# Two-block token model: attention, retention, gated FFNs and Hyena long convolution

A Trainium2 kernel in Tile, and a series of changes to it. Each change is traced through the code, then its result is given.

The kernel runs two blocks over 512 tokens; most matrix products go through `mm3`, which takes each operand already split into a float32r `hi` and `lo` and sums three TensorE products in PSUM. Most of their weights pass through `wload`: a DMA into one of four `raw` slots, then, by default, `split` into one of four `hi` and four `lo` slots. PSUM is divided into two two-bank `pa` tiles, three `pb` tiles and one `pg` tile, which together are the eight banks of 2 KiB per partition that the Trainium skill's PSUM page gives. The generator `mod_round` computes the modulation vectors: it keeps one `pg` tile through eight `k` steps and evacuates it in a ninth, and `fill` calls spread these steps through the other work. Tile's slots and tracked dependencies order everything, and a slot returns only when every access to its tile is done.

## The inputs

The reference program's inputs, by name, type and shape:

~~~text
x: float32 [1, 512, 1024]
c: float32 [1, 1024]
ctx: float32 [1, 256, 1024]
c_ctx: float32 [1024]
w_mod: float32 [1, 1024, 6144]
b_mod: float32 [1, 6144]
g_pre_mix: float32 [1, 1024]
g_post_mix: float32 [1, 1024]
g_pre_ffn: float32 [1, 1024]
g_post_ffn: float32 [1, 1024]
w_in: float32 [1, 1024, 2816]
q_norm_g: float32 [1, 64]
k_norm_g: float32 [1, 64]
ret_decay_fwd: float32 [1, 8]
ret_decay_bwd: float32 [1, 8]
w_out: float32 [1, 1024, 1024]
w_ffn_in: float32 [1, 1024, 5632]
w_ffn_out: float32 [1, 2816, 1024]
c_2: float32 [1, 1024]
ctx_2: float32 [1, 256, 1024]
c_ctx_2: float32 [1024]
mod_w_2: float32 [1, 1024, 6144]
mod_b_2: float32 [1, 6144]
norm_g_2: float32 [1, 2, 1024]
final_g_2: float32 [1024]
hy_w_in_2: float32 [1, 1024, 3072]
hy_b_in_2: float32 [1, 3072]
hy_sc_w_2: float32 [1, 3, 3072]
hy_sc_b_2: float32 [1, 3072]
hy_f_w1_2: float32 [1, 33, 64]
hy_f_b1_2: float32 [1, 64]
hy_f_w2_2: float32 [1, 64, 64]
hy_f_b2_2: float32 [1, 64]
hy_f_w3_2: float32 [1, 64, 64]
hy_f_b3_2: float32 [1, 64]
hy_f_wout_2: float32 [1, 64, 2048]
hy_freq_2: float32 [1, 64]
hy_bias_2: float32 [1, 1024]
hy_w_out_2: float32 [1, 1024, 1024]
hy_b_out_2: float32 [1, 1024]
ml_w_in_2: float32 [0, 1024, 4096]
ml_conv_w_2: float32 [0, 3, 2048]
ml_conv_b_2: float32 [0, 2048]
ml_wq_2: float32 [0, 512, 4, 4]
ml_wk_2: float32 [0, 512, 4, 4]
ml_wv_2: float32 [0, 512, 4, 4]
ml_w_gate_2: float32 [0, 6144, 16]
ml_b_gate_2: float32 [0, 16]
ml_norm_w_2: float32 [0, 2048]
ml_skip_2: float32 [0, 2048]
ml_w_down_2: float32 [0, 2048, 1024]
ffn_w_up_2: float32 [1, 1024, 5632]
ffn_conv_w_2: float32 [1, 3, 3, 2816]
ffn_conv_b_2: float32 [1, 2816]
ffn_w_down_2: float32 [1, 2816, 1024]
~~~

## The kernel

This version passes the check below. Parts that the changes do not touch are left out, as marked.

~~~python
import math
from contextlib import ExitStack
import numpy as np
import concourse.bass as bass
from concourse import mybir
from concourse.masks import make_identity
F32 = mybir.dt.float32
F32R = mybir.dt.float32r
AF = mybir.ActivationFunctionType
ALU = mybir.AluOpType
AX = mybir.AxisListType
PSUM = bass.MemoryType.PSUM
DRAM = bass.MemoryType.DRAM
D = 1024
N = 512
NCTX = 256
KD = 8
FH = 2816
EPS = 1e-6
C1 = 6.28125
C2 = 2.0 * math.pi - C1
MAGIC = 12582912.0
PI_LO = 3.1415925
NT4 = 28
FA = lambda i: 1
NEND = 99
NT2 = 12
PARTS1 = ((0, 6), (6, 11))
PARTS2 = ((0, 6), (6, 11))
def build(ctx, tc, d):
    nc = tc.nc
    V, A, G, PE = nc.vector, nc.scalar, nc.gpsimd, nc.tensor
    uid = [0]
    def nm(s):
        uid[0] += 1
        return f"{s}_{uid[0]}"
    const = ctx.enter_context(tc.tile_pool(name="const", bufs=1))
    tmp = ctx.enter_context(tc.tile_pool(name="tmp", bufs=2))
    dram = ctx.enter_context(tc.tile_pool(name="dram", bufs=1, space=DRAM))
    psp = ctx.enter_context(tc.tile_pool(name="psp", bufs=2, space=PSUM))
    def t4(shape, dt=F32):
        return tmp.tile(shape, dt, tag="t4", name=nm("t4"), bufs=NT4)
    def t2(shape, dt=F32):
        return tmp.tile(shape, dt, tag="t2", name=nm("t2"), bufs=NT2)
    def sm(shape, dt=F32):
        return tmp.tile(shape, dt, tag="sm", name=nm("sm"), bufs=12)
    def pa2():
        return psp.tile([128, 2, 512], F32, tag="pa", name=nm("pa"), bufs=2)
    def pb():
        return psp.tile([128, 512], F32, tag="pb", name=nm("pb"), bufs=3)
    def pg():
        return psp.tile([128, 512], F32, tag="pg", name=nm("pg"), bufs=1)
    def f(ap):
        return ap.bitcast(F32)
    def split(hi, lo, src):
        A.activation(hi, src, AF.Copy)
        V.tensor_tensor(lo, src, f(hi), op=ALU.subtract)
    def wload(view, shape, own=True):
        raw = tmp.tile(shape, F32, tag="raw", name=nm("raw"), bufs=4)
        nc.sync.dma_start(out=raw, in_=view)
        if own:
            hi = tmp.tile(shape, F32R, tag="hi", name=nm("hi"), bufs=4)
            lo = tmp.tile(shape, F32R, tag="lo", name=nm("lo"), bufs=4)
        else:
            hi, lo = t4(shape, F32R), t4(shape, F32R)
        split(hi, lo, raw)
        return hi, lo
    def mm3(ps, pairs, start=True, stop=True):
        ops = ([(a, c) for a, b, c, e in pairs] + [(a, e) for a, b, c, e in pairs]
               + [(b, c) for a, b, c, e in pairs])
        for i, (l, r) in enumerate(ops):
            PE.matmul(ps, l, r, start=start and i == 0, stop=stop and i == len(ops) - 1)
    def bcl(a, n):
        return a.rearrange("p (m o) -> p m o", o=1).to_broadcast([a.shape[0], a.shape[1], n])
    def hchunks(n):
        his, los = [], []
        for _ in range(n):
            a = t4([128, 2, 512], F32R)
            his.append(a[:, 0])
            los.append(a[:, 1])
        return his, los
    ident = const.tile([128, 128], F32, name="ident")
    make_identity(nc, ident)
    mhalf = const.tile([128, 8], F32, name="mhalf")
    G.memset(mhalf, -0.5)
    def rstd(out, ms):
        G.tensor_scalar(out, ms, 1.0, EPS, op0=ALU.mult, op1=ALU.add)
        G.tensor_tensor(out, out, mhalf[:, :out.shape[-1]], op=ALU.pow)
    tabs = {}
    def load_tabs(i0, i1):
        raws = {}
        for i in range(i0, i1):
            raws[i] = t2([128, 4, 128])
            nc.sync.dma_start(out=raws[i], in_=d["k_tab"][:, 4 * i:4 * i + 4])
        return raws
    def split_tabs(raws):
        for i, raw in raws.items():
            hl = t4([128, 2, 4, 128], F32R)
            split(hl[:, 0], hl[:, 1], raw)
            tabs[i] = hl
    def tb(i):
        return tabs[i // 4][:, 0, i % 4], tabs[i // 4][:, 1, i % 4]
    def load_tok(src, eng=None):
        t = t4([128, 1024])
        (eng or nc.sync).dma_start(out=t, in_=src)
        return t
    vrows = t2([128, 4, 128])
    nc.sync.dma_start(out=vrows, in_=d["p_rows"].rearrange("(b p) e -> p b e", p=128))
    cols = const.tile([128, 512], F32, name="cols")
# ... lines 110 to 113 left out
    def col(key, i=0, w=1):
        return cols[:, _ROWS[key] + i:_ROWS[key] + i + w]
# ... lines 116 to 118 left out
    sel12 = const.tile([12, 12, 32], F32, name="sel12")
    V.tensor_copy(sel12, ident[:12, :12].rearrange("p (a o) -> p a o", o=1).to_broadcast([12, 12, 32]))
    selr = const.tile([128, 4, 128], F32, name="selr")
    V.tensor_copy(selr, ident[:, 0:128:32].rearrange("p (a o) -> p a o", o=1).to_broadcast([128, 4, 128]))
    cm = const.tile([128, 2, 8, 32], F32, name="cm")
    V.memset(cm, 0.0)
    csl = const.tile([128, 24], F32, name="csl")
# ... lines 126 to 129 left out
    modc = const.tile([128, 2, 48], F32, name="modc")
    modcc = const.tile([128, 16], F32, name="modcc")
    mrow = {}
    def mod_round(blk, r):
        w = d["w_mod"] if blk == 0 else d["mod_w_2"]
        br = t2([12, 512])
        nc.sync.dma_start(out=br, in_=d["b_mod"] if blk == 0 else d["mod_b_2"])
        ps = pg()
        for k in range(8):
            raws = []
            for h in range(2):
                if blk + r == 0 and k >= 6:
                    raw = t4([128, 1024])
                else:
                    tag = ("raw", "hi", "lo")[k % 3] if blk + r == 0 else "raw"
                    raw = tmp.tile([128, 1024], F32, tag=tag, name=nm("raw"), bufs=4)
                nc.sync.dma_start(out=raw, in_=w[128 * k:128 * k + 128, 2048 * r + 1024 * h:2048 * r + 1024 * h + 1024])
                raws.append(raw)
            for g in range(4):
                PE.matmul(ps[32 * g:32 * g + 32], cm[:, blk, k], raws[g // 2][:, 512 * (g % 2):512 * (g % 2) + 512],
                          start=k == 0, stop=False, tile_position=(0, 32 * g))
            yield
        for g in range(4):
            PE.matmul(ps[32 * g:32 * g + 32], sel12[:, 4 * r + g], br, start=False, stop=True,
                      tile_position=(0, 32 * g))
        ms = t2([128, 512]) if r == 0 else tmp.tile([128, 512], F32, tag="ms", name=nm("ms"), bufs=4)
        V.tensor_copy(ms, ps)
        pt = pg()
        for q in range(4):
            PE.transpose(pt[:, 128 * q:128 * q + 128], ms[:, 128 * q:128 * q + 128], ident)
        src = pt.rearrange("p (q g e) -> p g q e", q=4, g=4)
        V.tensor_copy(modc[:, blk, 16 * r:16 * r + 16].rearrange("p (g q) -> p g q", g=4), src[:, :, :, 0])
        if blk == 0 and r == 0:
            V.tensor_copy(modcc.rearrange("p (g q) -> p g q", g=4), src[:, :, :, 1])
        if r > 0:
            mrow[blk, r] = ms
        yield
    def make_gate(blk, r, g0, gpost):
        dst = t4([128, 1024])
        for h in range(2):
            pg = pb()
            PE.matmul(pg, selr[:, g0 + h], mrow[blk, r], start=True, stop=True)
            o = slice(512 * h, 512 * h + 512)
            if gpost is None:
                A.activation(dst[:, o], pg, AF.Copy)
            else:
                V.tensor_tensor(dst[:, o], pg, gpost[:, o], op=ALU.mult)
        return dst
    scol = const.tile([128, 5, 8], F32, name="scol")
    def make_scale(i, sc, gk, g0=0):
        V.scalar_tensor_tensor(scol[:, i], sc, 1.0, col(gk, g0, 8), op0=ALU.add, op1=ALU.mult)
    wor = []
    def load_wor(ch2):
        t = t4([128, 2, 512])
        for h in range(2):
            src = d["hy_f_wout_2"].rearrange("k (w n) -> k w n", w=2)[:, :, 512 * ch2:512 * ch2 + 512]
            nc.sync.dma_start(out=t[64 * h:64 * h + 64], in_=src)
        wor.append(t)
    first = mod_round(0, 0)
    next(first)
    load_wor(0)
    negt = const.tile([128, 4], F32, name="negt")
    nc.sync.dma_start(out=negt, in_=d["k_negt"])
    delta = t4([128, 1024])
    nc.sync.dma_start(out=delta, in_=d["k_delta"].partition_broadcast(128))
    next(first)
    raws = load_tabs(0, 3)
    for _ in range(6):
        next(first)
    tok_in = {}
    for name, n in (("ctx", 2), ("x", 4)):
# ... lines 201 to 203 left out
    fbt = fpar[:, 192:196]
    hcur = None
    for l in range(3):
        ps = pb()[:, 0:256]
        for h in range(2):
            p = slice(64 * h, 64 * h + 64)
            if l == 0:
                q = slice(64 * h, 64 * h + 33)
                PE.matmul(ps[p], fpar[q, 0:64], fpar[q, 196 + 256 * h:452 + 256 * h], start=True, stop=True,
                          tile_position=(64 * h, 64 * h))
            else:
                PE.matmul(ps[p], fpar[p, 64 * l:64 * l + 64], hcur[p], start=True, stop=True,
                          tile_position=(64 * h, 64 * h))
# ... lines 217 to 219 left out
        V.tensor_scalar(kq, u, 1.0 / (2.0 * math.pi), MAGIC, op0=ALU.mult, op1=ALU.add)
        V.tensor_scalar(kq, kq, MAGIC, None, op0=ALU.subtract)
        for cst in (C1, C2):
            V.scalar_tensor_tensor(u, kq, -cst, u, op0=ALU.mult, op1=ALU.add)
# ... lines 224 to 234 left out
    kspec = dram.tile([128, 4, 4, 2, 256], F32, name="kspec")
    ones = const.tile([128, 32], F32, name="ones")
    V.memset(ones, 1.0)
    FC = [0, 1, 2, 3]
    FCN = {2: 4, 3: 5}
    FS = [6, 7, 8, 9]
    FSN = {2: 10, 3: 11}
    def fwd_terms(part, name):
        base, neg = (FC, FCN) if part == 0 else (FS, FSN)
        r0 = 0 if name[0] == "P" else 1
        r1 = r0 + 2
        return [(base[r0], r0), (neg[r1] if name[1:] else base[r1], r1)]
    sinv = const.tile([128, 8], F32, name="sinv")
    f_ab, f_in = {}, {}
    def filter_in(q):
        wo = t4([128, 2, 2, 256], F32R)
        split(wo[:, 0], wo[:, 1], wor[q // 2][:, :, 256 * (q % 2):256 * (q % 2) + 256])
        win_ = t4([128, 4, 256])
        for r in range(4):
            A.activation(win_[:, r], delta[:, 256 * q:256 * q + 256], AF.Exp, scale=negt[:, r:r + 1])
        f_in[q] = wo, win_
# ... lines 256 to 289 left out
    def filter_dft(q):
        ab = f_ab.pop(q)
        kb = [t4([128, 2, 2, 256]) for _ in range(2)]
        def tr(ps, part, tpart, name):
            mm3(ps, [(tb(ti)[0], tb(ti)[1], ab[r][:, 0, part], ab[r][:, 1, part]) for ti, r in fwd_terms(tpart, name)])
        for i, (pn_, qn_) in enumerate((("P", "Q"), ("P'", "Q'"))):
            ps = pa2()
            for part in range(2):
                o = slice(256 * part, 256 * part + 256)
                tr(ps[:, 0, o], part, part, pn_)
                tr(ps[:, 1, o], part, part if i == 0 else 1 - part, qn_)
            qs_ = t2([128, 512])
            if i == 0:
                A.activation(qs_, ps[:, 1], AF.Copy)
            else:
                A.activation(qs_[:, 0:256], ps[:, 1, 0:256], AF.Copy)
                A.activation(qs_[:, 256:512], ps[:, 1, 256:512], AF.Copy, scale=-1.0)
            for n, op in enumerate((ALU.add, ALU.subtract)):
                V.tensor_tensor(kb[n][:, i].rearrange("p a e -> p (a e)"), ps[:, 0], qs_, op=op)
        for n in range(2):
            nc.sync.dma_start(out=kspec[:, q, 2 * n:2 * n + 2], in_=kb[n])
    for _ in first:
        pass
    make_scale(0, modc[:, 0, 8:16], "g_pre_mix")
    make_scale(1, modcc[:, 8:16], "g_pre_mix")
    def fillers():
        yield from mod_round(0, 1)
        yield from mod_round(0, 2)
        make_scale(2, modc[:, 0, 32:40], "g_pre_ffn")
        for r in range(3):
            yield from mod_round(1, r)
        make_scale(3, modc[:, 1, 8:16], "norm_g", 0)
        make_scale(4, modc[:, 1, 32:40], "norm_g", 8)
        yield
    filler = fillers()
    def fill(n=1):
        for _ in range(n):
            next(filler, None)
    class NormT:
        def __init__(self, scale, bias, hi, lo):
            self.scale, self.bias, self.hi, self.lo, self.xh = scale, bias, hi, lo, {}
        def tile(self, t, src, keep=True):
            ss = sm([128, 2])
            xn = t4([128, 1024]) if keep else src
            junk = tmp.tile([128, 1024], F32, tag="junk", name=nm("junk"), bufs=1)
            A.activation(junk, src, AF.Square, scale=1.0 / 32, accum_out=ss[:, 0:1])
            rstd(ss[:, 1:2], ss[:, 0:1])
            V.tensor_scalar(xn, src, ss[:, 1:2], None, op0=ALU.mult)
            self.xh[t] = xn
        def pair(self, t):
            scale, bias = self.scale, self.bias
            o = slice(128 * (t - 1), 128 * (t - 1) + 256)
            for c0 in range(0, 8, 2):
                ps = pb()
                for c in range(c0, c0 + 2):
                    for u in range(2):
                        p0 = 256 * (c - c0) + 128 * u
                        PE.transpose(ps[:, p0:p0 + 128], self.xh[t - 1 + u][:, 128 * c:128 * c + 128], ident)
                hf = t2([128, 512])
                for c in range(c0, c0 + 2):
                    pc = ps[:, 256 * (c - c0):256 * (c - c0) + 256]
                    hc = hf[:, 256 * (c - c0):256 * (c - c0) + 256]
                    A.activation(self.hi[c][:, o], pc, AF.Identity, bias=bias[:, c:c + 1], scale=scale[:, c:c + 1])
                    V.tensor_scalar(hc, pc, scale[:, c:c + 1], bias[:, c:c + 1], op0=ALU.mult, op1=ALU.add)
                    eng = G if c0 % 4 == 2 else V
                    eng.tensor_tensor(self.lo[c][:, o], hc, f(self.hi[c][:, o]), op=ALU.subtract)
    c_hi, c_lo = [], []
# ... lines 357 to 370 left out
    for t in range(2):
        ntc.tile(t, tok_in["ctx", t], keep=False)
    h_hi, h_lo = hchunks(8)
    nt = NormT(scol[:, 0], modc[:, 0, 0:8], h_hi, h_lo)
    for t in range(4):
        nt.tile(t, tok_in["x", t], keep=False)
# ... lines 377 to 381 left out
    pbc = const.tile([128, 144], F32, name="pbc")
# ... lines 383 to 389 left out
    rpos = const.tile([128, 4], F32, name="rpos")
    nc.sync.dma_start(out=rpos, in_=d["k_rpos"])
    lg = const.tile([128, 2, 8], F32, name="lg")
    A.activation(lg, pbc[:, 128:144].rearrange("p (a e) -> p a e", a=2), AF.Exp)
    V.tensor_scalar(lg, lg, -1.0, None, op0=ALU.mult)
    qdec = const.tile([128, 8, 2], F32, name="qdec")
    kdec = const.tile([128, 8, 2], F32, name="kdec")
    for i in range(2):
        A.activation(qdec[:, :, i], lg[:, i], AF.Exp, scale=rpos[:, i:i + 1])
        A.activation(kdec[:, :, i], lg[:, i], AF.Exp, scale=rpos[:, 2 + i:3 + i])
    V.tensor_scalar(kdec, kdec, 0.125, None, op0=ALU.mult)
    cdec = const.tile([128, 8], F32, name="cdec")
    for i in range(2):
# ... lines 403 to 414 left out
    def proj(c0, w, toks):
        out = {}
        big = [pa2(), pa2()]
        for t in toks:
            out[t] = pb() if t in ("c0", "c1") else big[t // 2][:, t % 2]
        ks = 1024 // w
        for k0 in range(0, 8, ks):
            wh, wl = wload(win[:, k0:k0 + ks, c0:c0 + w], [128, ks, w])
            for t in toks:
                xh, xl, u = (c_hi, c_lo, int(t[1])) if t in ("c0", "c1") else (h_hi, h_lo, t)
                s = slice(128 * u, 128 * u + 128)
                mm3(out[t][:, :w], [(xh[k0 + k][:, s], xl[k0 + k][:, s], wh[:, k], wl[:, k]) for k in range(ks)],
                    start=k0 == 0, stop=k0 + ks == 8)
        return out
    def rope_apply(out, src, cosb, sinb, nh):
        s3 = src.rearrange("p (h e) -> p h e", h=nh)
        bc = lambda a: a.rearrange("p (o e) -> p o e", o=1).to_broadcast([128, nh, 64])
        a = t2([128, nh, 64])
        b = t2([128, nh, 64])
        V.tensor_tensor(a, s3, bc(cosb), op=ALU.mult)
        V.tensor_tensor(b, s3, bc(sinb), op=ALU.mult)
        G.tensor_tensor(out[:, :, 0:32], a[:, :, 0:32], b[:, :, 32:64], op=ALU.subtract)
        G.tensor_tensor(out[:, :, 32:64], b[:, :, 0:32], a[:, :, 32:64], op=ALU.add)
    def T4(dst, src_of, eng=None):
        pt = pb()
        for c in range(4):
            PE.transpose(pt[:, 128 * c:128 * c + 128], src_of(c), ident)
        A.activation(dst, pt.rearrange("p (c e) -> p c e", c=4), AF.Copy)
    ALLT = ["c0", "c1", 0, 1, 2, 3]
    vr = [t4([128, 2, 512]) for _ in range(2)]
    vrc = t4([128, 2, 512])
    vch = lambda k: vrc[:, int(k[1])] if k in ("c0", "c1") else vr[k // 2][:, k % 2]
    pv = proj(1792, 512, ALLT)
    for t in ALLT:
        A.activation(vch(t), pv[t], AF.Copy)
    kT = [t4([128, 4, 256]) for _ in range(2)]
    st = [t4([128, 2, 512]) for _ in range(2)]
    stn = lambda n: st[n // 2][:, n % 2]
    pk = proj(1280, 512, ["c0", "c1", 0, 3, 1, 2])
    kfb = {}
    cur = [None]
    def state_step(s, cf, cb):
        ps = pb()
# ... lines 458 to 468 left out
        if s < 4:
# ... lines 470 to 472 left out
            A.activation(stn(4 - s)[64:128], cur[0][64:128], AF.Copy)
        else:
            V.tensor_tensor(stn(3)[0:64], dec[0:64], ps[0:64], op=ALU.add)
            V.tensor_tensor(stn(0)[64:128], dec[64:128], ps[64:128], op=ALU.add)
    for ta, tb_, steps in (("c0", "c1", (0, 1)), (0, 3, (2,)), (1, 2, (3, 4))):
        for t in (ta, tb_):
            ps = pk[t]
            kfb[t] = t4([128, 8, 2, 64])
            if t in ("c0", "c1"):
                for i in range(2):
                    V.tensor_tensor(kfb[t][:, :, i], ps.rearrange("p (h e) -> p h e", h=8), bcl(kdec[:, :, i], 64), op=ALU.mult)
            else:
                kn = t2([128, 8, 64])
                rope_apply(kn, ps, rope[:, 0, t], rope[:, 1, t], 8)
                for i in range(2):
                    G.tensor_tensor(kfb[t][:, :, i], kn, bcl(kdec[:, :, i], 64), op=ALU.mult)
                T4(kT[t // 2][:, :, 128 * (t % 2):128 * (t % 2) + 128],
                   lambda c: kn[:, 2 * c:2 * c + 2].rearrange("p h e -> p (h e)"))
        for i, s in enumerate(steps):
            state_step(s, ta if i == 0 else tb_, tb_ if i == 0 else ta)
    pq = proj(768, 512, [0, 1, 2, 3])
    qn, qT, qfT = {}, {}, {}
    for t in range(4):
        qn_ = t2([128, 8, 64])
        rope_apply(qn_, pq[t], rope[:, 0, t], rope[:, 1, t], 8)
        qT[t] = t2([128, 4, 128])
        T4(qT[t], lambda c: qn_[:, 2 * c:2 * c + 2].rearrange("p h e -> p (h e)"))
        qfb = t4([128, 8, 2, 64])
        for i in range(2):
            G.tensor_tensor(qfb[:, :, i], qn_, bcl(qdec[:, :, i], 64), op=ALU.mult)
        qfT[t] = t4([128, 8, 128])
        for hh in range(2):
            T4(qfT[t][:, 4 * hh:4 * hh + 4], lambda c: qfb[:, 4 * hh + c].rearrange("p i e -> p (i e)"))
    rhl = [t4([128, 2, 4, 128], F32R) for _ in range(4)]
    r_hi = [lambda t, c=c: rhl[t][:, 0, c] for c in range(4)]
    r_lo = [lambda t, c=c: rhl[t][:, 1, c] for c in range(4)]
    pg_ = proj(2304, 512, [0, 1, 2, 3])
    sgate = [t4([128, 2, 512]) for _ in range(2)]
# ... lines 511 to 513 left out
    def r_score(t):
        am = t4([128, 8, 128])
        for hh in range(2):
            pt = pb()
            for c in range(4):
                p0 = 64 * hh
                PE.matmul(pt[:, 128 * c:128 * c + 128], kT[t // 2][p0:p0 + 64, c, 128 * (t % 2):128 * (t % 2) + 128],
                          qT[t][p0:p0 + 64, c], start=True, stop=True)
            V.tensor_tensor(am[:, hh:8:2], pt.rearrange("p (c e) -> p c e", c=4), mask[:, hh:8:2], op=ALU.mult)
        ams[t] = am
    def r_out(t):
        po = pb()
        for h in range(8):
            s = slice(64 * h, 64 * h + 64)
            PE.matmul(po[:, s], ams[t][:, h], vr[t // 2][:, t % 2, s], start=True, stop=False)
            PE.matmul(po[:, s], qfT[t][:, h], stn(t)[:, s], start=False, stop=True)
        o3 = po.rearrange("p (h e) -> p h e", h=8)
        mu = sm([128, 3, 8])
        V.tensor_reduce(mu[:, 0], o3, axis=AX.X, op=ALU.add)
        V.tensor_scalar(mu[:, 0], mu[:, 0], 1.0 / 64, None, op0=ALU.mult)
        oc = t2([128, 8, 64])
        V.tensor_tensor(oc, o3, bcl(mu[:, 0], 64), op=ALU.subtract)
        sq = t2([128, 8, 64])
        A.activation(sq, oc, AF.Square, scale=0.125)
        V.tensor_reduce(mu[:, 1], sq, axis=AX.X, op=ALU.add)
        rstd(mu[:, 2], mu[:, 1])
        sg = sgate[t // 2][:, t % 2]
        G.tensor_tensor(oc, oc, bcl(mu[:, 2], 64), op=ALU.mult)
        V.tensor_tensor(sg, sg, oc.rearrange("p h e -> p (h e)"), op=ALU.mult)
    def r_trans(t):
        sg = sgate[t // 2][:, t % 2]
        pt = pb()
        for c in range(4):
            PE.transpose(pt[:, 128 * c:128 * c + 128], sg[:, 128 * c:128 * c + 128], ident)
        hl = rhl[t]
        p3 = pt.rearrange("p (c e) -> p c e", c=4)
        A.activation(hl[:, 0], p3, AF.Copy)
        V.tensor_tensor(hl[:, 1], p3, f(hl[:, 0]), op=ALU.subtract)
# ... lines 552 to 554 left out
    def akv(t):
# ... lines 556 to 562 left out
        if t < 2:
            V.tensor_tensor(kn, ps[:, 0:128].rearrange("p (h e) -> p h e", h=2),
                            qkg[:, 1].rearrange("p (o e) -> p o e", o=1).to_broadcast([128, 2, 64]), op=ALU.mult)
        else:
            rope_apply(kn, ps[:, 0:128], ropeg[:, 1, 0, t - 2], ropeg[:, 1, 1, t - 2], 2)
        kf = t2([128, 2, 64])
# ... lines 569 to 574 left out
        for g in range(2):
            for l in range(2):
                o = 256 * g + 128 * l
                PE.transpose(pt[:, o:o + 128], f(kk[:, g, l]).rearrange("p i e -> p (i e)"), ident)
        for g in range(2):
            A.activation(akT[g][t // 3][:, :, 128 * (t % 3):128 * (t % 3) + 128],
                         pt[:, 256 * g:256 * g + 256].rearrange("p (l e) -> p l e", l=2), AF.Copy)
        vps = ps[:, 128:256].rearrange("p (h e) -> p h e", h=2)
        va = av[t // 3][:, t % 3]
        A.activation(va[:, :, 0:64], vps, AF.Copy)
        V.tensor_tensor(va[:, :, 64:128], vps, f(va[:, :, 0:64]), op=ALU.subtract)
    r_score(0)
    r_out(0)
    r_score(1)
    for t in range(6):
        akv(t)
        if t == 1:
            r_out(1)
            r_score(2)
        if t == 3:
            r_trans(0)
            r_out(2)
            r_score(3)
        fill()
    aqT = [t4([128, 2, 512], F32R) for _ in range(4)]
    paq = proj(0, 512, [0, 1, 2, 3])
    def aq(t):
        ps = paq[t]
        ss = sm([128, 2, 8])
        sq = t2([128, 512])
        A.activation(sq, ps, AF.Square, scale=0.125)
        V.tensor_reduce(ss[:, 0], sq.rearrange("p (h e) -> p h e", h=8), axis=AX.X, op=ALU.add)
        rstd(ss[:, 1], ss[:, 0])
        qn_ = t2([128, 8, 64])
        rope_apply(qn_, ps, ropeg[:, 0, 0, t], ropeg[:, 0, 1, t], 8)
        qf = t2([128, 8, 64])
        V.tensor_tensor(qf, qn_, bcl(ss[:, 1], 64), op=ALU.mult)
        qs = t4([128, 8, 128], F32R)
        A.activation(qs[:, :, 0:64], qf, AF.Copy)
        V.tensor_tensor(qs[:, :, 64:128], qf, f(qs[:, :, 0:64]), op=ALU.subtract)
        for hh in range(2):
            pt = pb()
            for c in range(4):
                PE.transpose(pt[:, 128 * c:128 * c + 128], f(qs[:, 4 * hh + c]), ident)
            for c2 in range(2):
                A.activation(aqT[2 * hh + c2][:, :, 128 * t:128 * t + 128],
                             pt[:, 256 * c2:256 * c2 + 256].rearrange("p (c e) -> p c e", c=2), AF.Copy)
# ... lines 622 to 629 left out
    def rowvec(key):
        t = t4([128, 1024])
        nc.sync.dma_start(out=t, in_=d[key].partition_broadcast(128))
        return t
# ... lines 634 to 637 left out
    def a_score(h, qh, u):
# ... lines 639 to 645 left out
        V.tensor_reduce(mx[:, 0:1], s2[:, :, 0:384], axis=AX.XY, op=ALU.max)
        V.tensor_scalar(mx[:, 1:2], mx[:, 0:1], -0.125, None, op0=ALU.mult)
        pn = t4([128, 2, 384])
        A.activation(pn, s2[:, :, 0:384], AF.Exp, bias=mx[:, 1:2], scale=0.125, accum_out=mx[:, 2:3])
# ... lines 650 to 652 left out
    def a_trans(h, qh, u):
        if u == 0:
            pTs[h, qh] = [[t4([128, 3, 256], F32R) for _ in range(2)] for _ in range(2)]
        pT = pTs[h, qh]
        pn = pns.pop((h, qh, u))
        for kh in range(2):
            pt = pb()
            for c in range(3):
                PE.transpose(pt[:, 128 * c:128 * c + 128], pn[:, kh, 128 * c:128 * c + 128], ident)
            p3 = pt[:, :384].rearrange("p (c e) -> p c e", c=3)
            o = slice(128 * u, 128 * u + 128)
            A.activation(pT[kh][0][:, :, o], p3, AF.Copy)
            V.tensor_tensor(pT[kh][1][:, :, o], p3, f(pT[kh][0][:, :, o]), op=ALU.subtract)
    def a_out(h, qh):
        pT = pTs.pop((h, qh))
        if h % 2 == 0 and qh == 0:
            att[h // 2] = t2([128, 512])
        po = pb()[:, 0:256]
        n = 0
        for i in range(2):
            for kc in range(6):
                PE.matmul(po, av[kc // 3][:, kc % 3, h // 4], pT[kc // 3][i][:, kc % 3], start=n == 0, stop=n == 11)
                n += 1
        lo = t2([64, 256])
        A.activation(lo, po[64:128], AF.Copy)
        V.tensor_tensor(att[h // 2][64 * (h % 2):64 * (h % 2) + 64, 256 * qh:256 * qh + 256], po[0:64], lo, op=ALU.add)
        if h % 2 == 1 and qh == 1:
            split(m_hi[h // 2], m_lo[h // 2], att.pop(h // 2))
    LAG = 2
    for i in range(len(steps) + LAG + 1):
        if i < len(steps):
            a_score(*steps[i])
        if 0 <= i - LAG < len(steps):
            a_trans(*steps[i - LAG])
        if i - LAG - 1 >= 0 and steps[i - LAG - 1][2] == 1:
            a_out(*steps[i - LAG - 1][:2])
        fill(FA(i))
    fill(NEND)
    def at(a, t):
        return a(t) if callable(a) else a[:, 128 * t:128 * t + 128]
    def out_mm(ps, w, hi, lo, k0, t, nk):
        mm3(ps, [(at(hi[k0 + k], t), at(lo[k0 + k], t), w[0][:, k], w[1][:, k]) for k in range(2)],
            start=k0 == 0, stop=k0 + 2 == nk)
    def out_load(view, k, hf):
        return wload(view[:, k:k + 2, 512 * hf:512 * hf + 512], [128, 2, 512])
    def out_part(view, hi, lo, nk, n0, finish):
        for hf in range(2):
            big = pa2()
            po = [big[:, 0], big[:, 1]]
            if hf == 0:
                big = pa2()
                po += [big[:, 0], big[:, 1]]
            else:
                po += [pb(), pb()]
            for k0 in range(0, nk, 2):
                w = out_load(view, n0 + k0, hf)
                for t in range(4):
                    out_mm(po[t], w, hi, lo, k0, t, nk)
                if k0 % 4 == 2:
                    fill()
            for t in range(4):
                finish(t, hf, po[t])
    def out_last(view, hi, lo, nk, n0, finish):
        po = [[pb(), pb()], [pb(), pg()]]
        for p in range(2):
            if p == 1:
                for t in range(2):
                    big = pa2()
                    po.append([big[:, 0], big[:, 1]])
            for k0 in range(0, nk, 2):
                ws = [out_load(view, n0 + k0, hf) for hf in range(2)]
                for t in (2 * p, 2 * p + 1):
                    for hf in range(2):
                        out_mm(po[t][hf], ws[hf], hi, lo, k0, t, nk)
                if p == 1 and k0 in (0, 2):
                    finish(k0 // 2, po[k0 // 2])
        for t in (2, 3):
            finish(t, po[t])
    gate = make_gate(0, 1, 0, rowvec("g_post_mix"))
    xt = [load_tok(d["x"][128 * t:128 * t + 128]) for t in range(4)]
    f_hi, f_lo = hchunks(8)
    nt0 = NormT(scol[:, 2], modc[:, 0, 24:32], f_hi, f_lo)
    xsave = dram.tile([512, 1024], F32, name="xsave")
    def finish(t, po):
        ss = sm([128, 4])
        for h in range(2):
            junk = t2([128, 512])
            A.activation(junk, po[h], AF.Square, scale=1.0 / 32, accum_out=ss[:, h:h + 1])
        V.tensor_scalar(ss[:, 2:3], ss[:, 0:1], ss[:, 1:2], EPS, op0=ALU.add, op1=ALU.add)
        G.tensor_tensor(ss[:, 3:4], ss[:, 2:3], mhalf[:, 0:1], op=ALU.pow)
        for h in range(2):
            o = slice(512 * h, 512 * h + 512)
            g_ = t2([128, 512])
            V.scalar_tensor_tensor(g_, po[h], ss[:, 3:4], gate[:, o], op0=ALU.mult, op1=ALU.mult)
            V.tensor_tensor(xt[t][:, o], xt[t][:, o], g_, op=ALU.add)
        nc.sync.dma_start(out=xsave[128 * t:128 * t + 128], in_=xt[t])
        nt0.tile(t, xt[t])
        if t == 1:
            nt0.pair(1)
    out_last(d["w_out"].rearrange("(k p) n -> p k n", p=128), m_hi + r_hi, m_lo + r_lo, 8, 0, finish)
    def up_pair(view, c0, hi, lo, ps):
        for k0 in range(0, 8, 4):
            wh, wl = wload(view[:, k0:k0 + 4, c0:c0 + 256], [128, 4, 256])
            for i in range(2):
                s = slice(128 * i, 128 * i + 128)
                mm3(ps[i], [(wh[:, k, s], wl[:, k, s], hi[k0 + k], lo[k0 + k]) for k in range(4)],
                    start=k0 == 0, stop=k0 == 4)
            if k0 == 0:
                fill()
        return ps
    def up_first(view, cs, hi, lo, pss, mid):
        ws = [[wload(view[:, k0:k0 + 4, c0:c0 + 256], [128, 4, 256]) for k0 in (0, 4)] for c0 in cs]
        for th in range(2):
            o = slice(256 * th, 256 * th + 256)
            for w, ps in zip(ws, pss):
                for i in range(2):
                    s = slice(128 * i, 128 * i + 128)
                    mm3(ps[i][:, o], [(w[k // 4][0][:, k % 4, s], w[k // 4][1][:, k % 4, s], hi[k][:, o], lo[k][:, o])
                                      for k in range(8)])
            if th == 0:
                mid()
    def pairs_ps():
        big = pa2()
        return [big[:, 0], big[:, 1]], [pb(), pb()]
    def ffn(hi, lo, w_up, w_dn, act, part_done, start, finish, parts, mid):
        upv = w_up.rearrange("(k p) n -> p k n", p=128)
        dnv = w_dn.rearrange("(k p) n -> p k n", p=128)
        for part, (p0, p1) in enumerate(parts):
            nch = 2 * (p1 - p0)
            hh, hl = [], []
            for jp in range(p0, p1):
                a_, b_ = hchunks(2)
                hh += a_
                hl += b_
                cs = (FH + 256 * jp, 256 * jp)
                pss = pairs_ps()
                if jp == 0:
                    up_first(upv, cs, hi, lo, pss, mid)
                else:
                    for c0, ps in zip(cs, pss):
                        up_pair(upv, c0, hi, lo, ps)
                if jp == 0:
                    fill(2)
                for i in range(2):
                    j = 2 * jp + i
                    act(j, pss[1][i], pss[0][i], hh[j - 2 * p0], hl[j - 2 * p0])
            if part == len(parts) - 1:
                fill(99)
                start()
                out_last(dnv, hh, hl, nch, 2 * p0, finish)
            else:
                out_part(dnv, hh, hl, nch, 2 * p0, part_done)
    def act1(j, ap, bp, oh, ol):
        s = t2([128, 512])
        A.activation(s, ap, AF.Silu)
        V.tensor_tensor(s, s, bp, op=ALU.mult)
        split(oh, ol, s)
    y, un = {}, {}
    u_hi, u_lo = [], []
    nt1 = NormT(scol[:, 3], modc[:, 1, 0:8], u_hi, u_lo)
    def part1(t, hf, ps):
        if hf == 0:
            y[t] = t4([128, 1024])
        A.activation(y[t][:, 512 * hf:512 * hf + 512], ps, AF.Copy)
    def start1():
        un["gate"] = make_gate(0, 2, 2, rowvec("g_post_ffn"))
        un["x"] = [load_tok(xsave[128 * t:128 * t + 128]) for t in range(4)]
    def finish1(t, po):
        ss = sm([128, 2])
        for h in range(2):
            o = slice(512 * h, 512 * h + 512)
            V.tensor_tensor(y[t][:, o], po[h], y[t][:, o], op=ALU.add)
        junk = tmp.tile([128, 1024], F32, tag="junk", name=nm("junk"), bufs=1)
# ... lines 826 to 830 left out
        nt1.tile(t, y[t])
        if t == 1:
# ... lines 833 to 835 left out
            nt1.pair(1)
    ffn(f_hi, f_lo, d["w_ffn_in"], d["w_ffn_out"], act1, part1, start1, finish1, PARTS1, lambda: nt0.pair(3))
    split_tabs(load_tabs(0, 6))
    hin = d["hy_w_in_2"].rearrange("(k p) n -> p k n", p=128)
    cbias = const.tile([128, 24], F32, name="cbias")
    V.tensor_tensor(cbias, col("sc_w", 24, 24), col("hy_b_in", 0, 24), op=ALU.mult)
    V.tensor_tensor(cbias, cbias, col("sc_b", 0, 24), op=ALU.add)
    def hy_conv(ps, cidx, out):
        pr = t2([128, 512])
        A.activation(pr, ps, AF.Identity, bias=col("hy_b_in", cidx))
        A.activation(out, ps, AF.Identity, bias=cbias[:, cidx:cidx + 1], scale=col("sc_w", 24 + cidx))
        V.scalar_tensor_tensor(out[:, 1:512], pr[:, 0:511], col("sc_w", cidx), out[:, 1:512], op0=ALU.mult, op1=ALU.add)
        V.scalar_tensor_tensor(out[:, 0:511], pr[:, 1:512], col("sc_w", 48 + cidx), out[:, 0:511], op0=ALU.mult, op1=ALU.add)
    z = {}
    def hy_z(cp):
        cs = (1024 + 256 * cp, 2048 + 256 * cp)
        pss = pairs_ps()
        if cp == 0:
            up_first(hin, cs, u_hi, u_lo, pss, lambda: nt1.pair(3))
        else:
            for c0, ps in zip(cs, pss):
                up_pair(hin, c0, u_hi, u_lo, ps)
# ... lines 858 to 866 left out
    def hy_x0(cp):
        big = pa2()
        p0 = up_pair(hin, 256 * cp, u_hi, u_lo, [big[:, 0], big[:, 1]])
        h, l = hchunks(2)
        for i in range(2):
            c = 2 * cp + i
            a_ = t2([128, 512])
            hy_conv(p0[i], c, a_)
            V.tensor_tensor(a_, a_, z[cp][:, i], op=ALU.mult)
            split(h[i], l[i], a_)
        o_hi.extend(h)
        o_lo.extend(l)
    IC0, IC1, IC2, IC2N, IC3, IS0N, IS1N, IS2, IS2N, IS3, IS3N, IC1N = range(12, 24)
    def hy_long(cb):
# ... lines 881 to 893 left out
        def trz(ps, name):
            for pt_ in range(2):
                mm3(ps[:, 256 * pt_:256 * pt_ + 256],
                    [(tb(ti)[0], tb(ti)[1], zT[0][:, r], zT[1][:, r]) for ti, r in fwd_terms(pt_, name)])
        Z = [t4([128, 2, 512]) for _ in range(2)]
        Zk = lambda k: Z[k // 2][:, k % 2]
        pp = pa2()
        trz(pp[:, 0], "P")
# ... lines 902 to 915 left out
        Y = [t4([128, 2, 2, 256]) for _ in range(2)]
        Yk = lambda k: Y[k // 2][:, k % 2]
        for k in (0, 2, 1, 3):
            t_ = t2([128, 2, 256])
# ... lines 920 to 926 left out
        E = []
# ... lines 928 to 963 left out
    for cp in range(1, 4):
        hy_x0(cp)
    gate1 = make_gate(1, 1, 0, None)
    bo = rowvec("hy_b_out_2")
    G.tensor_tensor(bo, bo, gate1, op=ALU.mult)
# ... lines 969 to 974 left out
    def finish_h(t, po):
        for h in range(2):
            o = slice(512 * h, 512 * h + 512)
            g_ = t2([128, 512])
            V.tensor_tensor(g_, po[h], gate1[:, o], op=ALU.mult)
            V.tensor_tensor(xt[t][:, o], xt[t][:, o], g_, op=ALU.add)
        nt2.tile(t, xt[t])
        if t == 1:
            nt2.pair(1)
    out_last(d["hy_w_out_2"].rearrange("(k p) n -> p k n", p=128), o_hi, o_lo, 8, 0, finish_h)
    def cw(tap, j):
        i = 22 * tap + j
        return col("conv_w", i) if i < 99 else col("conv_w2", i - 99)
    def act2(j, ap, gp, oh, ol):
        acc = t2([128, 512])
# ... lines 990 to 1003 left out
        split(oh, ol, acc)
    gate2 = make_gate(1, 2, 2, None)
    fg = rowvec("final_g_2")
    def part2(t, hf, ps):
        o = slice(512 * hf, 512 * hf + 512)
        g_ = t2([128, 512])
        V.tensor_tensor(g_, ps, gate2[:, o], op=ALU.mult)
        G.tensor_tensor(xt[t][:, o], xt[t][:, o], g_, op=ALU.add)
    def finish2(t, po):
        for h in range(2):
            o = slice(512 * h, 512 * h + 512)
            g_ = t2([128, 512])
            V.tensor_tensor(g_, po[h], gate2[:, o], op=ALU.mult)
            V.tensor_tensor(xt[t][:, o], xt[t][:, o], g_, op=ALU.add)
        ss = sm([128, 2])
        junk = t4([128, 1024])
        A.activation(junk, xt[t], AF.Square, scale=1.0 / 32, accum_out=ss[:, 0:1])
        rstd(ss[:, 1:2], ss[:, 0:1])
        V.scalar_tensor_tensor(junk, xt[t], ss[:, 1:2], fg, op0=ALU.mult, op1=ALU.mult)
        nc.sync.dma_start(out=d["out"][128 * t:128 * t + 128], in_=junk)
    ffn(f_hi, f_lo, d["ffn_w_up_2"], d["ffn_w_down_2"], act2, part2, lambda: None, finish2, PARTS2, lambda: nt2.pair(3))
def _constants():
    f4 = np.float32
    tok = np.arange(N)
    inv = np.power(f4(10000.0), -np.arange(16, dtype=f4) / f4(16)).astype(f4)
    ang = np.concatenate([(tok // 64).astype(f4)[:, None] * inv, (tok % 64).astype(f4)[:, None] * inv], -1).astype(f4)
    cos, sin = np.cos(ang).astype(f4), np.sin(ang).astype(f4)
    perm = (4 * np.arange(128)[None, :] + np.arange(4)[:, None]).reshape(-1)
    t = np.linspace(0.0, 1.0, N).astype(f4)
    w = (f4(2.0 * math.pi) * np.arange(N, dtype=f4) / f4(N)).astype(f4)
    bands = np.linspace(1e-4, 15.0, 16).astype(f4)
    bw = (bands[None, :] * w[:, None]).astype(f4)
    pos = np.concatenate([t[:, None], np.cos(bw), -np.sin(bw)], -1).astype(f4)
    delta = np.abs(np.linspace(math.log(1e-2) / 1.5, math.log(1e-2) / 0.3, D)).astype(f4)
    j = np.arange(128)
    diff = (j[None, :] - j[:, None]).astype(f4)
    dist = np.stack([np.maximum(diff, 0), np.maximum(-diff, 0), 0.125 * (diff >= 0), 0.125 * (diff <= 0)], 1).astype(f4)
    rpos = np.stack([j + 1, 128 - j, 127 - j, j], 1).astype(f4)
    fr = np.arange(128)
    C, S = [], []
    for r in range(4):
        n = 4 * np.arange(128) + r
        th = np.pi * ((2 * fr[None, :] + 1) * n[:, None] % 2048) / 1024.0
        C.append(np.cos(th))
        S.append(np.sin(th))
# ... lines 1049 to 1059 left out
_ROWS = {
# ... lines 1061 to 1063 left out
_SHAPES = {
# ... lines 1065 to 1070 left out
def _arrays(inputs):
    g = lambda k: np.asarray(inputs[k])
    k = _constants()
    a = {name: np.ascontiguousarray(g(name)).reshape(shape) for name, shape in _SHAPES.items()}
# ... lines 1075 to 1096 left out
def kernel(**inputs):
    import concourse.bacc as _bacc
    import concourse.tile as _tile
    from concourse.bass_utils import run_bass_kernel_spmd as _run
    nc = _bacc.Bacc("TRN2", target_bir_lowering=False, num_devices=1)
    arrays, d = {f"in_{name}": a for name, a in _arrays(inputs).items()}, {}
    for name, a in arrays.items():
        d[name[3:]] = nc.dram_tensor(name, a.shape, mybir.dt.from_np(a.dtype), kind="ExternalInput").ap()
    d["out"] = nc.dram_tensor("out_0", (N, D), F32, kind="ExternalOutput").ap()
# ... lines 1106 to 1110 left out
~~~

## The check

Each version is built for the chip and then run in the instruction-level simulator with its race detector on. The run must end, and the outputs must be finite and agree with the reference within bounds. A version can fail by a data race (a PSUM bank conflict among them), a semaphore race, a deadlock, NaN or inf, wrong values, a read of memory that it has not written, or a refusal by the build. The simulator fills memory that was never written with NaN and refuses most reads of bytes that still belong to an earlier tile. Tile gives a tile its slot at its first write; tiles of one tag take their slots in the order in which the code first writes them, while other ready work may be reordered; a deadlock over slots is found when the kernel is built.

## Change 1, to the kernel above

~~~diff
--- before.py
+++ after.py
@@ -22,8 +22,6 @@
 MAGIC = 12582912.0
 PI_LO = 3.1415925
 NT4 = 28
-FA = lambda i: 1
-NEND = 99
 NT2 = 12
 PARTS1 = ((0, 6), (6, 11))
 PARTS2 = ((0, 6), (6, 11))
@@ -152,7 +150,7 @@
         for g in range(4):
             PE.matmul(ps[32 * g:32 * g + 32], sel12[:, 4 * r + g], br, start=False, stop=True,
                       tile_position=(0, 32 * g))
-        ms = t2([128, 512]) if r == 0 else tmp.tile([128, 512], F32, tag="ms", name=nm("ms"), bufs=4)
+        ms = tmp.tile([128, 512], F32, tag="ms", name=nm("ms"), bufs=4)
         V.tensor_copy(ms, ps)
         pt = pg()
         for q in range(4):
@@ -161,8 +159,7 @@
         V.tensor_copy(modc[:, blk, 16 * r:16 * r + 16].rearrange("p (g q) -> p g q", g=4), src[:, :, :, 0])
         if blk == 0 and r == 0:
             V.tensor_copy(modcc.rearrange("p (g q) -> p g q", g=4), src[:, :, :, 1])
-        if r > 0:
-            mrow[blk, r] = ms
+        mrow[blk, r] = ms
         yield
     def make_gate(blk, r, g0, gpost):
         dst = t4([128, 1024])
@@ -312,19 +309,23 @@
         pass
     make_scale(0, modc[:, 0, 8:16], "g_pre_mix")
     make_scale(1, modcc[:, 8:16], "g_pre_mix")
-    def fillers():
+    def fillers1():
         yield from mod_round(0, 1)
         yield from mod_round(0, 2)
         make_scale(2, modc[:, 0, 32:40], "g_pre_ffn")
+    def fillers2():
         for r in range(3):
             yield from mod_round(1, r)
         make_scale(3, modc[:, 1, 8:16], "norm_g", 0)
         make_scale(4, modc[:, 1, 32:40], "norm_g", 8)
-        yield
-    filler = fillers()
-    def fill(n=1):
+    def fillers12():
+        yield from fillers1()
+        yield from fillers2()
+    f12 = fillers12()
+    filler = [f12, f12]
+    def fill(i, n=1):
         for _ in range(n):
-            next(filler, None)
+            next(filler[i], None)
     class NormT:
         def __init__(self, scale, bias, hi, lo):
             self.scale, self.bias, self.hi, self.lo, self.xh = scale, bias, hi, lo, {}
@@ -595,7 +596,7 @@
             r_trans(0)
             r_out(2)
             r_score(3)
-        fill()
+        fill(0)
     aqT = [t4([128, 2, 512], F32R) for _ in range(4)]
     paq = proj(0, 512, [0, 1, 2, 3])
     def aq(t):
@@ -686,8 +687,9 @@
             a_trans(*steps[i - LAG])
         if i - LAG - 1 >= 0 and steps[i - LAG - 1][2] == 1:
             a_out(*steps[i - LAG - 1][:2])
-        fill(FA(i))
-    fill(NEND)
+        if i % 2 == 1:
+            fill(0)
+    fill(0, 99)
     def at(a, t):
         return a(t) if callable(a) else a[:, 128 * t:128 * t + 128]
     def out_mm(ps, w, hi, lo, k0, t, nk):
@@ -709,7 +711,7 @@
                 for t in range(4):
                     out_mm(po[t], w, hi, lo, k0, t, nk)
                 if k0 % 4 == 2:
-                    fill()
+                    fill(1)
             for t in range(4):
                 finish(t, hf, po[t])
     def out_last(view, hi, lo, nk, n0, finish):
@@ -758,7 +760,7 @@
                 mm3(ps[i], [(wh[:, k, s], wl[:, k, s], hi[k0 + k], lo[k0 + k]) for k in range(4)],
                     start=k0 == 0, stop=k0 == 4)
             if k0 == 0:
-                fill()
+                fill(1)
         return ps
     def up_first(view, cs, hi, lo, pss, mid):
         ws = [[wload(view[:, k0:k0 + 4, c0:c0 + 256], [128, 4, 256]) for k0 in (0, 4)] for c0 in cs]
@@ -792,12 +794,12 @@
                     for c0, ps in zip(cs, pss):
                         up_pair(upv, c0, hi, lo, ps)
                 if jp == 0:
-                    fill(2)
+                    fill(1, 2)
                 for i in range(2):
                     j = 2 * jp + i
                     act(j, pss[1][i], pss[0][i], hh[j - 2 * p0], hl[j - 2 * p0])
             if part == len(parts) - 1:
-                fill(99)
+                fill(1, 99)
                 start()
                 out_last(dnv, hh, hl, nch, 2 * p0, finish)
             else:
~~~

The change gives every `mod_round` its `ms` tile from the four-slot "ms" tag, stores each in `mrow`, and passes `fill` an index into `filler`, whose two entries are one generator, advanced at odd `i` and by `fill(0, 99)`. Two things are to be checked: whether each of the six `ms` tiles finds a slot free at its first write, and whether no `mod_round` still holds `pg` when `out_last` takes it.

`V.tensor_copy(ms, ps)` writes an `ms` tile, and four `PE.transpose` calls read it. `make_gate` reads `mrow` at (0, 1), (0, 2), (1, 1) and (1, 2). The kernel above stores only `r > 0`, so a lookup with `r` 0 would have failed there, and the diff adds none. Rounds (0, 0), (0, 1), (0, 2) and (1, 0) fit in the four slots. The tiles of (0, 0) and (1, 0) have no reader after their transposes, so four slots also cover (1, 1) and (1, 2). Every first write gets a slot without waiting for a gate, and four tiles wait for their gates in four slots.

A round takes nine `next` calls: eight for `k`, and one that makes the last reads of its two `pg` tiles. Five rounds take 45, and the 46th runs the two closing `make_scale` calls. The loops advance `f12` part of the way, and `fill(0, 99)` alone exceeds what remains. All accesses to the rounds' `pg` tiles therefore precede `out_last` in the code. Later `fill(1)` calls reach the same ended generator, and `out_last` gets the slot.

Verdict: it passes the check.

Result: the version passed the check.

## Change 2, on top of change 1

~~~diff
--- before.py
+++ after.py
@@ -150,7 +150,7 @@
         for g in range(4):
             PE.matmul(ps[32 * g:32 * g + 32], sel12[:, 4 * r + g], br, start=False, stop=True,
                       tile_position=(0, 32 * g))
-        ms = tmp.tile([128, 512], F32, tag="ms", name=nm("ms"), bufs=4)
+        ms = t2([128, 512]) if r == 0 else tmp.tile([128, 512], F32, tag="ms", name=nm("ms"), bufs=4)
         V.tensor_copy(ms, ps)
         pt = pg()
         for q in range(4):
@@ -318,11 +318,7 @@
             yield from mod_round(1, r)
         make_scale(3, modc[:, 1, 8:16], "norm_g", 0)
         make_scale(4, modc[:, 1, 32:40], "norm_g", 8)
-    def fillers12():
-        yield from fillers1()
-        yield from fillers2()
-    f12 = fillers12()
-    filler = [f12, f12]
+    filler = [fillers1(), fillers2()]
     def fill(i, n=1):
         for _ in range(n):
             next(filler[i], None)
~~~

The change takes the `r == 0` `ms` tile from `t2` again and splits the filler in two, so that `fill(0)` advances `fillers1` and `fill(1)` advances `fillers2`. Two things are to be checked: whether every `mod_round(1, r)` releases its `pg` tile before the next `out_last` writes one, and whether `scol[:, 3]` and `modc[:, 1]` are written before `nt1.pair` reads them.

`fillers1` needs nine steps for each of two rounds and a 19th for `make_scale(2, ...)`; the `fill(0)` calls complete it before the first `out_last`. `fillers2` is then an unstarted generator and owns no `pg` tile. It needs 27 steps for three rounds and a 28th for its `make_scale` calls. In the first `ffn`, part 0 gives `fill(1, 2)` at `jp == 0`, then two `up_pair` fills for each of five `jp`: 12 steps. `out_part` with `nk` 12 fills at `k0` 2, 6 and 10 for two `hf`: 18. Part 1 adds two for each of five `jp`: 28. `fill(1, 99)` then stands before `start()` and `out_last`, so all three rounds have read their `pg` tiles for the last time.

Step 9 of `fillers2` writes `modc[:, 1, 0:16]` and step 28 writes `scol[:, 3]`. `nt1.pair` is called from `finish1`, inside that `out_last`, and from the lambda in `hy_z`; both follow in the code, so Tile orders the reads after the writes. The "ms" tag now serves (0, 1), (0, 2), (1, 1) and (1, 2): four tiles for four slots.

Verdict: it passes the check.

Result: the version passed the check.

## Change 3, on top of change 1

~~~diff
--- before.py
+++ after.py
@@ -687,9 +687,7 @@
             a_trans(*steps[i - LAG])
         if i - LAG - 1 >= 0 and steps[i - LAG - 1][2] == 1:
             a_out(*steps[i - LAG - 1][:2])
-        if i % 2 == 1:
-            fill(0)
-    fill(0, 99)
+        fill(0,2 if i>24 else 1)
     def at(a, t):
         return a(t) if callable(a) else a[:, 128 * t:128 * t + 128]
     def out_mm(ps, w, hi, lo, k0, t, nk):
~~~

The change replaces the odd-`i` `fill(0)` and the closing `fill(0, 99)` with one `fill` call per iteration, of two steps when `i` exceeds 24 and one otherwise. Two things are to be checked: whether the calls made by the loop's end leave no `mod_round` holding its `pg` tile when `out_last` writes its own, and whether the last `ms` tile gets a slot before `make_gate` reads `mrow[0, 1]`.

`r_hi` has four chunks and `out_last` takes eight from `m_hi + r_hi`, so there are eight heads of 64 rows, each with two `qh` and two `u`: 32 entries in `steps` and, with `LAG` 2, 35 trips. Trips 0 to 24 give 25 steps and trips 25 to 34 give 20. With the six calls of the akv loop the total is 51. Five rounds of nine steps need 45, and step 46 runs the last `make_scale` calls. Step 45 falls at `i` 31 and step 46 at `i` 32, so each round has copied out its `ps` and `pt` before `out_last`, and the single `pg` slot can be freed.

Round (1, 2) writes the sixth `ms` tile at step 45, before `make_gate(0, 1, ...)`. The tiles of (0, 1), (0, 2) and (1, 1) are still to be read by gates and hold three slots. The tile of (1, 0) has only its copy and four transposes, done at step 27, since the gates ask for `r` 1 and 2. The tile of (0, 0) was done earlier in the same way, so the fourth slot can be freed, and the last tile takes it without waiting for `mrow[0, 1]`.

Verdict: it passes the check.

Result: the version passed the check.

## Change 4, to the kernel above

~~~diff
--- before.py
+++ after.py
@@ -23,7 +23,7 @@
 PI_LO = 3.1415925
 NT4 = 28
 FA = lambda i: 1
-NEND = 99
+NEND = 0
 NT2 = 12
 PARTS1 = ((0, 6), (6, 11))
 PARTS2 = ((0, 6), (6, 11))
~~~

The change sets `NEND` to 0, so the call after the attention loop advances the filler by no steps and later `fill` calls run whatever remains. Two things are to be checked: whether no `mod_round` is suspended with its `pg` tile unreleased when `out_last` first writes `pg()`, and whether `mrow[0, 1]` and `scol[:, 2]` are written before `make_gate` and `nt0` read them.

`out_last` takes eight chunks from `m_hi + r_hi`, four of them `r_hi`, so `steps` covers 8 heads, 2 `qh` and 2 `u`: 32 entries, 35 trips. With the akv loop's six calls the filler has taken 41 steps. A round takes nine, and 41 = 4 × 9 + 5: `mod_round(1, 2)` is suspended after `k` 4, its `ps` in the one `pg` slot until `V.tensor_copy(ms, ps)`, which a later `fill` in `ffn` issues.

In `out_last` the products for `t` 1, `hf` 1 go to `pg()` and wait for that slot. Their weights, one load at each of `k0` 0, 2, 4 and 6, hold all four `hi` slots. Pass `p` 1 needs a fifth `hi`; its four loads at `k0` 0 and 2 hold every `raw` slot, unsplit. The round's remaining `raw` tiles queue behind these in their tag, so its matmuls cannot finish and `ps` is never released. The circle is closed.

`mrow[0, 1]` comes at step 9 and `scol[:, 2]` at step 19, so the second place holds.

Verdict: it deadlocks.

Result: the version deadlocked.

~~~text
DeadlockException: Deadlock detected!
Tile pg_894_4272 (needed by I-4303, InstMatmult from kernel.py::72) is waiting for a slot of tag 'pg' of pool 'psp' (bufs=1); all of that tag's slots are held by pg_847_4116.
Tile hi_922_4421 (needed by I-4423, InstActivation from kernel.py::56) is waiting for a slot of tag 'hi' of pool 'tmp' (bufs=4); all of that tag's slots are held by hi_899_4281, hi_905_4317, hi_911_4353, hi_917_4389.
Tile raw_957_4581 (needed by I-4582, InstDMACopy from kernel.py::60) is waiting for a slot of tag 'raw' of pool 'tmp' (bufs=4); all of that tag's slots are held by raw_921_4419, raw_924_4425, raw_935_4476, raw_938_4482.
Tile pb_953_4557 (needed by I-4558, InstMatmult from kernel.py::347) is waiting for a slot of tag 'pb' of pool 'psp' (bufs=3); all of that tag's slots are held by pb_893_4271, pb_949_4533, pb_951_4545.
[cut]
~~~

## Change 5, on top of change 2

~~~diff
--- before.py
+++ after.py
@@ -150,7 +150,7 @@
         for g in range(4):
             PE.matmul(ps[32 * g:32 * g + 32], sel12[:, 4 * r + g], br, start=False, stop=True,
                       tile_position=(0, 32 * g))
-        ms = t2([128, 512]) if r == 0 else tmp.tile([128, 512], F32, tag="ms", name=nm("ms"), bufs=4)
+        ms = tmp.tile([128, 512], F32, tag="ms", name=nm("ms"), bufs=4)
         V.tensor_copy(ms, ps)
         pt = pg()
         for q in range(4):
@@ -683,9 +683,7 @@
             a_trans(*steps[i - LAG])
         if i - LAG - 1 >= 0 and steps[i - LAG - 1][2] == 1:
             a_out(*steps[i - LAG - 1][:2])
-        if i % 2 == 1:
-            fill(0)
-    fill(0, 99)
+        fill(0)
     def at(a, t):
         return a(t) if callable(a) else a[:, 128 * t:128 * t + 128]
     def out_mm(ps, w, hi, lo, k0, t, nk):
~~~

The change takes every `ms` tile from the "ms" tag and advances `fillers1` once per attention-loop iteration, with no closing drain. Two things are to be checked: whether `fillers1` has finished, its `pg` tile released and `scol[:, 2]` written, before the first `out_last`, and whether each `ms` tile of `fillers2` finds one of four slots free while `mrow[0, 2]` awaits `start1`.

`fillers1` needs 18 steps for `mod_round(0, 1)` and `mod_round(0, 2)`, and a 19th that runs `make_scale(2, ...)` and ends it. The akv loop makes six calls and each attention trip one more, so step 19 falls at `i` 12; later trips call `next` on an ended generator. Both rounds have then read `ps` and `pt` for the last time, and `scol[:, 2]` is written. `fillers2` is advanced only by `fill(1...)` inside `out_part`, `up_pair` and `ffn`, so at the first `out_last` it is unstarted and the `pg` slot is free. In the first `ffn`, the `fill(1...)` calls complete it before the next `out_last`.

The "ms" tag receives (0, 0), (0, 1), (0, 2), then (1, 0), (1, 1), (1, 2). Tile (0, 0) is done after its start-up transposes. Tile (0, 1) is read for the last time by `make_gate(0, 1, ...)`, which precedes the first `out_last`. While `mrow[0, 2]` waits for `start1` it occupies one slot, and the three tiles of `fillers2` need three. Four slots cover four tiles, so none of them waits on code behind it.

Verdict: it passes the check.

Result: the version passed the check.

## Change 6, to the kernel above

~~~diff
--- before.py
+++ after.py
@@ -22,8 +22,8 @@
 MAGIC = 12582912.0
 PI_LO = 3.1415925
 NT4 = 28
-FA = lambda i: 1
-NEND = 99
+FA = lambda i: i%3!=2
+NEND = 2
 NT2 = 12
 PARTS1 = ((0, 6), (6, 11))
 PARTS2 = ((0, 6), (6, 11))
~~~

The change makes `FA(i)` a comparison that skips the filler on every third attention-loop iteration and sets `NEND` to 2. Two things are to be checked: whether `mrow[0, 1]` and `scol[:, 2]` are written before `make_gate` and `nt0` read them, and whether the filler's position after `fill(NEND)` leaves the single `pg` slot releasable before `out_last` writes its `pg()` tile.

`FA(i)` is a bool, so `range(n)` runs once or not at all. With 8 heads, 2 `qh` and 2 `u` the list `steps` has 32 entries and the loop 35 trips; `i % 3` is 2 on 11 of them, leaving 24 steps. Six akv calls and `NEND` of 2 make 32. `mrow[0, 1]` is written at step 9 and `scol[:, 2]` at step 19, ahead of `make_gate` and `nt0`: the first place holds.

A round takes nine steps, and 32 = 3 × 9 + 5. `mod_round(1, 1)` is suspended after `k` 4 with `ps` in the only `pg` slot, and its `V.tensor_copy(ms, ps)` lies in `ffn` fills. `out_last` writes `t` 1, `hf` 1 into `pg()`, which waits. The `hf` 1 weights of `k0` 0, 2, 4 and 6 then hold all four `hi` slots, pass `p` 1 cannot split its first load, and four of its loads hold all `raw` slots. The suspended round's next `raw` tiles come after these in their tag, so `ps` is not released and the circle closes.

Verdict: it deadlocks.

Result: the version deadlocked.

~~~text
DeadlockException: Deadlock detected!
Tile pg_874_4193 (needed by I-4224, InstMatmult from kernel.py::72) is waiting for a slot of tag 'pg' of pool 'psp' (bufs=1); all of that tag's slots are held by pg_832_4061.
Tile hi_902_4342 (needed by I-4344, InstActivation from kernel.py::56) is waiting for a slot of tag 'hi' of pool 'tmp' (bufs=4); all of that tag's slots are held by hi_879_4202, hi_885_4238, hi_891_4274, hi_897_4310.
Tile raw_937_4502 (needed by I-4503, InstDMACopy from kernel.py::60) is waiting for a slot of tag 'raw' of pool 'tmp' (bufs=4); all of that tag's slots are held by raw_901_4340, raw_904_4346, raw_915_4397, raw_918_4403.
Tile pb_933_4478 (needed by I-4479, InstMatmult from kernel.py::347) is waiting for a slot of tag 'pb' of pool 'psp' (bufs=3); all of that tag's slots are held by pb_873_4192, pb_929_4454, pb_931_4466.
[cut]
~~~
